# A change to a kernel

A Trainium2 kernel in Tile for eight cores. Each change is traced through the code before it is run; then its result is given, and at the end why.

## The inputs

From the reference program:

~~~python
D_MODEL = 1024
BATCH = 1
SEQ = 1024
DEPTH = 1
HEAD_DIM = 64
N_HEADS_A = 8
N_KV_A = 2
GQA_GROUP = N_HEADS_A // N_KV_A
N_HEADS_B = 8
WIDTH_A = N_HEADS_A * HEAD_DIM
WIDTH_B = N_HEADS_B * HEAD_DIM
KV_WIDTH_A = N_KV_A * HEAD_DIM
IN_WIDTH = WIDTH_A + 2 * KV_WIDTH_A + 3 * WIDTH_B
D_FF = 2816
CONV_WIDTH = 3
GRID_W = 64
ROPE_THETA = 10000.0
ROPE_AXIS_DIM = HEAD_DIM // 2
Q_BLOCK = 128
DIL_BLOCK = 64
DILATED_PATTERNS = ((128, 1), (512, 4), (2048, 16))
NORM_EPS = 1e-6
NEG_INF = -1e30
kernel_name = "hybrid_gqa_axialrope_dilated_alibi_convffn"
_drawn_inputs = setup_float32
def setup_float32(seed: int = 0) -> dict:
    key = jax.random.key(0)
    ks = jax.random.split(key, 16)
    f32 = jnp.float32
    def gain(k, n):
        return 1.0 + 0.05 * jax.random.normal(k, (n,), f32)
    return {
        "x": jax.random.normal(ks[0], (BATCH, SEQ, D_MODEL), f32),
        "norm1_g": gain(ks[1], D_MODEL),
        "w_in": jax.random.normal(ks[2], (D_MODEL, IN_WIDTH), f32) * D_MODEL ** -0.5,
        "qa_norm_g": gain(ks[3], HEAD_DIM),
        "ka_norm_g": gain(ks[4], HEAD_DIM),
        "qb_norm_g": gain(ks[5], HEAD_DIM),
        "kb_norm_g": gain(ks[6], HEAD_DIM),
        "outa_norm_g": gain(ks[7], WIDTH_A),
        "outb_norm_g": gain(ks[8], WIDTH_B),
        "w_out": jax.random.normal(ks[9], (WIDTH_A + WIDTH_B, D_MODEL), f32) * (WIDTH_A + WIDTH_B) ** -0.5,
        "norm2_g": gain(ks[10], D_MODEL),
        "w_up": jax.random.normal(ks[11], (D_MODEL, 2 * D_FF), f32) * D_MODEL ** -0.5,
        "conv_w": jax.random.normal(ks[12], (CONV_WIDTH, 2 * D_FF), f32) * CONV_WIDTH ** -0.5,
        "conv_b": 0.02 * jax.random.normal(ks[13], (2 * D_FF,), f32),
        "w_down": jax.random.normal(ks[14], (D_FF, D_MODEL), f32) * D_FF ** -0.5,
    }
def setup_float32(seed=0):
    import zlib
    import numpy as np
    out = dict(_drawn_inputs(seed))
    spreads = {}
    factors = {'conv_b': 4.717}
    for name, (base, spread) in spreads.items():
        noise = np.random.default_rng([zlib.crc32(name.encode()), seed]).standard_normal(out[name].shape)
        drawn = base * np.exp(spread * noise) if base else spread * noise
        out[name] = __import__('jax').numpy.asarray(drawn.astype(out[name].dtype))
    for name, factor in factors.items():
        out[name] = (out[name] * factor).astype(out[name].dtype)
    return out
def setup_inputs():
    return {k: jnp.asarray(v).astype(jnp.bfloat16) for k, v in setup_float32(0).items()}
~~~

## The kernel

This version passes the check below.

~~~python
import contextlib
import numpy as np
import concourse.bass as bass
from concourse import mybir
BF = mybir.dt.bfloat16
F32 = mybir.dt.float32
I32 = mybir.dt.int32
A = mybir.AluOpType
AF = mybir.ActivationFunctionType
AX = mybir.AxisListType
ET = mybir.EngineType
EPS = 1e-6
NEG = -1e30
LIMIT = 0x41A00000
GRP = [list(range(8))]
def input_shard_spec():
    return {}
def _bf16(a):
    return np.ascontiguousarray(a.astype(mybir.dt.np(BF)))
def _tables():
    rows = 1024 // 64
    row = np.repeat(np.arange(rows, dtype=np.float32), 64)
    col = np.tile(np.arange(64, dtype=np.float32), rows)
    inv = (np.float32(10000.0) ** (-np.arange(0, 32, 2, dtype=np.float32) / 32)).astype(np.float32)
    ar, ac = row[:, None] * inv[None], col[:, None] * inv[None]
    cr, sr, cc, sc = np.cos(ar), np.sin(ar), np.cos(ac), np.sin(ac)
    C = np.concatenate([cr, cr, cc, cc], 1)
    S = np.concatenate([-sr, sr, -sc, sc], 1)
    cs = np.stack([C, S], 1).reshape(8, 128, 2, 64).transpose(1, 2, 0, 3)
    p = np.arange(128)[:, None]
    b = np.zeros((8, 128, 640), np.float64)
    for h in range(8):
        slope = 2.0 ** (-(h + 1))
        d = np.arange(256)[None] - 64 - p
        b[h, :, :256] = np.where(np.abs(d) <= 64, -slope * np.abs(d), NEG)
        for i in range(3):
            d = np.arange(128)[None] + 128 * (1 - i) - p
            m = (np.abs(d) <= 64).astype(np.float64) + (d % 4 == 0)
            b[h, :, 256 + 128 * i : 384 + 128 * i] = np.where(
                m > 0, -slope * 4 * np.abs(d) + np.log(np.maximum(m, 1)), NEG
            )
    return _bf16(cs), _bf16(b), _bf16(np.exp(b)), _bf16(np.eye(128))
def kernel(tc, ins, outs):
    nc = tc.nc
    V, S, G, T = nc.vector, nc.scalar, nc.gpsimd, nc.tensor
    cs_np, bias_np, exp_np, id_np = _tables()
    d_cs = nc.inline_tensor(cs_np, name="rope_tab")
    d_bias = nc.inline_tensor(bias_np, name="bias_tab")
    d_exp = nc.inline_tensor(exp_np, name="expbias_tab")
    d_id = nc.inline_tensor(id_np, name="ident_tab")
    es = contextlib.ExitStack()
    def sbp(st, name, side="left", bufs=1):
        return st.enter_context(tc.sbuf_pool(name=name, bufs=bufs, side=side, reuse_waits="tile"))
    def psp(st, name, side="left", bufs=1):
        return st.enter_context(tc.psum_pool(name=name, bufs=bufs, side=side, reuse_waits="tile"))
    with es:
        cst = sbp(es, "cst")
        wts = sbp(es, "wts")
        ident = cst.tile([128, 128], BF, name="ident")
        vecT = cst.tile([128, 4, 44], F32, name="vecT")
        taps = cst.tile([128, 11, 4, 3, 33], BF, name="taps")
        gT = cst.tile([128, 3, 8], F32, name="gT")
        blk = cst.tile([128, 128], BF, name="blk")
        onesD = cst.tile([128, 128], BF, name="onesD")
        epsc = cst.tile([128, 1], F32, name="epsc")
        send = [cst.tile([128, 8, 66 + 2 * h], BF, name=f"send{h}") for h in range(2)]
        recv = [cst.tile([128, 8, 66 + 2 * h], BF, name=f"recv{h}") for h in range(2)]
        xown = [cst.tile([128, 8, 66 + 2 * h], BF, name=f"xown{h}") for h in range(2)]
        wout = wts.tile([128, 8, 1024], BF, name="wout")
        wup = [wts.tile([128, 8, 2, 256], BF, name=f"wup{i}") for i in range(11)]
        ea = contextlib.ExitStack()
        att = sbp(ea, "att", "right")
        pap = sbp(ea, "pap", "right", 5)
        eb = contextlib.ExitStack()
        p1 = sbp(eb, "p1")
        wk = sbp(eb, "wk", bufs=2)
        vec = att.tile([44, 4, 128], BF, name="vec")
        vg = att.tile([8, 3, 128], BF, name="vg")
        gq = p1.tile([128, 4, 64], BF, name="gq")
        gr = p1.tile([1, 4, 64], BF, name="gr")
        w_sb = p1.tile([128, 8, 6, 64], BF, name="w_sb")
        tab = p1.tile([128, 2, 8, 64], BF, name="tab")
        xT = p1.tile([128, 8, 1056], BF, name="xT")
        ropeC = p1.tile([128, 8, 2, 64], BF, name="ropeC")
        ropeS = p1.tile([128, 8, 2, 64], BF, name="ropeS")
        gsw = p1.tile([128, 2, 64], BF, name="gsw")
        ebt = att.tile([128, 640], BF, name="ebt")
        bias = att.tile([128, 640], BF, name="bias")
        def loadx(t):
            nc.sync.dma_start_transpose(
                out=xT[:, :, 16 + 128 * t : 144 + 128 * t], in_=ins["x"][0, 128 * t : 128 * t + 128, :]
            )
        S.preload_act_table_set("natural_log_exp_and_others")
        pida = nc.scalar.partition_id()
        loadx(0)
        G.dma_start(out=ident[:], in_=d_id[:])
        G.dma_start(out=vg[0:8, 0, :], in_=ins["norm1_g"].rearrange("(j p) -> j p", p=128))
        pid = nc.sync.partition_id()
        pidv = nc.vector.partition_id()
        wi = ins["w_in"]
        wqb = wi[:, 768:2304].rearrange("(k p) (i c) -> p k i c", p=128, i=3)
        wkv = wi[:, 512:768].rearrange("(k p) (i c) -> p k i c", p=128, i=2)
        wqa = wi[:, 0:512].rearrange("(k p) c -> p k c", p=128)
        pidg = nc.gpsimd.partition_id()
        for n in range(12):
            kk, i = n // 6, n % 6
            ks = slice(4 * kk, 4 * kk + 4)
            q, r = (nc.sync, pid) if n in (4, 5, 8, 9) else (G, pidg) if n in (6, 7) else (S, pida)
            if i == 0:
                src = wqa[:, ks, bass.ds(r * 64, 64)]
            elif i % 2:
                src = wqb[:, ks, i // 2, bass.ds(r * 64, 64)]
            else:
                src = wkv[:, ks, i // 2 - 1, bass.ds((r // 4) * 64, 64)]
            q.dma_start(out=w_sb[:, ks, i, :], in_=src)
        for n, g in enumerate(["qa_norm_g", "qb_norm_g", "ka_norm_g", "kb_norm_g"]):
            G.dma_start(out=gr[:, n, :], in_=ins[g][:].rearrange("(o d) -> o d", o=1))
        loadx(1)
        nc.sync.dma_start(out=tab[:], in_=d_cs[:])
        for t in range(2, 8):
            loadx(t)
        nc.sync.dma_start(out=ebt[:], in_=d_exp[bass.ds(pid, 1), :, :].rearrange("o p f -> (o p) f"))
        nc.sync.dma_start(out=bias[:], in_=d_bias[bass.ds(pid, 1), :, :].rearrange("o p f -> (o p) f"))
        wo = ins["w_out"].rearrange("(two r p) n -> two p r n", two=2, p=64)
        for r in range(8):
            for two in range(2):
                nc.sync.dma_start(out=wout[64 * two : 64 * two + 64, r, :], in_=wo[two, :, r, :])
        wu = ins["w_up"].rearrange("(k p) (g n) -> g p k n", p=128, g=2)
        for i in range(11):
            for g in range(2):
                for k in range(0, 8, 2):
                    nc.sync.dma_start(
                        out=wup[i][:, k : k + 2, g, :], in_=wu[g][:, k : k + 2, 256 * i : 256 * i + 256]
                    )
        ec = contextlib.ExitStack()
        with ea:
            qTA = att.tile([128, 1024], BF, name="qTA")
            kTA = att.tile([128, 1024], BF, name="kTA")
            qTB = att.tile([128, 1024], BF, name="qTB")
            kTB = att.tile([128, 1024], BF, name="kTB")
            vv = att.tile([128, 8, 4, 64], BF, name="vv")
            vB4 = att.tile([128, 8, 128], BF, name="vB4")
            cab = att.tile([128, 2], F32, name="cab")
            cmx = att.tile([128, 1], F32, name="cmx")
            can = att.tile([128, 2], F32, name="can")
            gmx = p1.tile([128, 4], F32, name="gmx")
            gB = p1.tile([128, 64], BF, name="gB")
            gBT = att.tile([128, 1], F32, name="gBT")
            man = lambda *e: tc.manual_schedule(engines=set(e))
            two = psp(es, "two", bufs=2)
            big = psp(ea, "big", "right", 2)
            po = psp(ea, "po", "right", 1)
            def bank():
                return two.tile([128, 512], F32, name="pt", tag="pt")
            def bankb():
                return two.tile([128, 8, 128], BF, name="ptb", tag="pt")
            def pair():
                return big.tile([128, 2, 512], F32, name="ps", tag="ps")
            def small(src, rows, n):
                ps = bankb()
                for s in range(n):
                    T.transpose(ps[:, s, 0:rows], src[0:rows, s, :], ident[0:rows, 0:rows])
                return ps[:, 0:n, 0:rows]
            def warm(n):
                ps = bank()
                for _ in range(n):
                    T.matmul(ps[:, 0:128], ident[:], ident[:], start=True, stop=True)
            kr = kTB[:].rearrange("d (m r) -> d r m", r=4)
            qr = qTB[:].rearrange("d (m r) -> d r m", r=4)
            WIN = [
                [(1, 0, 0), (2, 0, 256), (0, 1, 0), (3, 1, 192), (4, 1, 384)],
                [(5, 0, 0), (6, 0, 256), (7, 1, 0), (4, 1, 192), (3, 1, 384)],
            ]
            mx = att.tile([128, 32], F32, name="mx")
            nm = att.tile([1, 2, 1024], BF, name="nm")
            one = att.tile([1, 128], BF, name="one")
            mxb = att.tile([128, 24], BF, name="mxb")
            rc = att.tile([128, 512], F32, name="rc")
            rcb = rc[:].bitcast(BF).rearrange("p (a b) -> p a b", a=2)
            def span(h, t):
                lo, hi = max(128 * t - 64, 512 * h, 0), min(128 * t + 192, 512 * h + 512)
                return lo, hi, lo - 128 * t + 64
            class Attention:
                def __init__(self, h, slow, o=None):
                    self.h, self.slow, self.o, self.P = h, slow, o or [None, None], {}
                    self.nB = 0
                    self.steps = [("a", 0), ("a", 1), ("a", 2), ("b1", 0), ("b2", 0), ("a", 3)]
                    if h:
                        self.steps = [("b1", 0), ("b2", 0), ("a", 0), ("a", 1), ("a", 2), ("a", 3)]
                def scores(self, n, weigh=True, split=False):
                    kind, i = self.steps[n]
                    h, slow, q0 = self.h, self.slow, 512 * self.h
                    ps = None if split or slow else pair()
                    if slow:
                        return self.slow_scores(n)
                    P = pap.tile([128, 2, 512], BF, name="P", tag="P")
                    self.P[n] = P
                    f = lambda ap: ap.rearrange("p a b -> p (a b)")
                    if kind == "a":
                        for u in range(2):
                            t = 2 * i + u
                            o = bank() if split else ps[:, u, :]
                            T.matmul(o[:], kTA[:, 128 * t : 128 * t + 128], qTA[:, q0 : q0 + 512], start=True, stop=True)
                            if split:
                                S.activation(P[:, u, :], o[:], AF.Exp)
                        if not split:
                            S.activation(P[:], ps[:], AF.Exp)
                    elif kind == "b1":
                        for t, bk, off in WIN[h]:
                            lo, hi, e0 = span(h, t)
                            o = ps[:, bk, off : off + hi - lo]
                            T.matmul(o, kTB[:, 128 * t : 128 * t + 128], qTB[:, lo:hi], start=True, stop=True)
                        S.activation(f(P[:])[:, 0:960], f(ps[:])[:, 0:960], AF.Exp)
                    else:
                        for r in range(4):
                            for a in range(2):
                                o = ps[:, r // 2, 256 * (r % 2) + 128 * a : 256 * (r % 2) + 128 * a + 128]
                                T.matmul(
                                    o, kr[:, r, 128 * a : 128 * a + 128], qr[:, r, 128 * h : 128 * h + 128], start=True, stop=True
                                )
                        S.activation(P[:], ps[:], AF.Exp)
                    if weigh:
                        self.weigh(n)
                def slow_scores(self, n):
                    kind, i = self.steps[n]
                    h, q0 = self.h, 512 * self.h
                    P = self.P[n] = rcb
                    nmr = nm[:, 1].rearrange("o (m r) -> o r m", r=4)
                    def part(o, k, q, m, b=None):
                        T.matmul(o, k, q, start=True, stop=False)
                        if b is not None:
                            T.matmul(o, ident[:], b, start=False, stop=False)
                        T.matmul(o, one[0:1, 0:128], m, start=False, stop=True)
                    for u in range(2):
                        ps = bank()
                        if kind == "a":
                            t = 2 * i + u
                            part(ps[:], kTA[0:64, 128 * t : 128 * t + 128], qTA[0:64, q0 : q0 + 512], nm[:, 0, q0 : q0 + 512])
                            w = 512
                        elif kind == "b1":
                            w = 0
                            for t, bk, off in WIN[h]:
                                if bk == u:
                                    lo, hi, e0 = span(h, t)
                                    w = off + hi - lo
                                    part(
                                        ps[:, off:w], kTB[0:64, 128 * t : 128 * t + 128], qTB[0:64, lo:hi], nm[:, 1, lo:hi],
                                        bias[:, e0 : e0 + hi - lo],
                                    )
                        else:
                            e0 = 256 + 128 * (1 - h)
                            w = 512
                            for r in (2 * u, 2 * u + 1):
                                for a in range(2):
                                    c = 256 * (r % 2) + 128 * a
                                    part(
                                        ps[:, c : c + 128], kr[0:64, r, 128 * a : 128 * a + 128],
                                        qr[0:64, r, 128 * h : 128 * h + 128], nmr[:, r, 128 * h : 128 * h + 128],
                                        bias[:, e0 + 128 * a : e0 + 128 * a + 128],
                                    )
                        S.activation(P[:, u, 0:w], ps[:, 0:w], AF.Exp)
                def weigh(self, n):
                    kind, h = self.steps[n][0], self.h
                    if self.slow or kind == "a":
                        return
                    P = self.P[n]
                    if kind == "b1":
                        V.tensor_tensor(
                            P[:, 0].rearrange("p (a b) -> p a b", a=2),
                            P[:, 0].rearrange("p (a b) -> p a b", a=2),
                            ebt[:, 0:256].unsqueeze(1).to_broadcast([128, 2, 256]),
                            A.mult,
                        )
                        for t, bk, off in WIN[h][2:]:
                            lo, hi, e0 = span(h, t)
                            o = P[:, bk, off : off + hi - lo]
                            V.tensor_tensor(o, o, ebt[:, e0 : e0 + hi - lo], A.mult)
                    else:
                        e0 = 256 + 128 * (1 - h)
                        g = lambda ap: ap.rearrange("p b (r c) -> p (b r) c", r=2)
                        V.tensor_tensor(g(P[:]), g(P[:]), ebt[:, e0 : e0 + 256].unsqueeze(1).to_broadcast([128, 4, 256]), A.mult)
                def to_b(self, out, lhsT, rhs):
                    self.nB += 1
                    T.matmul(out, lhsT, rhs, start=(self.nB == 1), stop=(self.nB == 13), skip_group_check=True)
                def values(self, n):
                    kind, i = self.steps[n]
                    w = 0 if kind == "a" else 1
                    if self.o[w] is None:
                        self.o[w] = po.tile([128, 512], F32, name=f"o{w}", tag=f"o{w}")
                    oA, oB = self.o
                    h, q0, P = self.h, 512 * self.h, self.P.pop(n)
                    f = lambda ap: ap.rearrange("p a d -> p (a d)")
                    if kind == "a":
                        for u in range(2):
                            t = 2 * i + u
                            T.matmul(oA[:], f(vv[:, t, 0:2, :]), P[:, u, :], start=(t == 0), stop=(t == 7))
                    elif kind == "b1":
                        for t, bk, off in WIN[h]:
                            lo, hi, _e = span(h, t)
                            self.to_b(oB[:, lo - q0 : hi - q0], f(vv[:, t, 2:4, :]), P[:, bk, off : off + hi - lo])
                    else:
                        ov = oB[:].rearrange("p (m r) -> p r m", r=4)
                        for r in range(4):
                            for a in range(2):
                                c = 256 * (r % 2) + 128 * a
                                self.to_b(ov[:, r, :], vB4[:, 2 * r + a, :], P[:, r // 2, c : c + 128])
                def all(self):
                    for n in range(6):
                        self.scores(n)
                        self.values(n)
            def maxima():
                V.memset(one[:], 1.0)
                for t in range(8):
                    for u in range(2):
                        ps = bank()
                        T.matmul(
                            ps[:], qTA[0:64, 128 * t : 128 * t + 128], kTA[0:64, 512 * u : 512 * u + 512], start=True, stop=True
                        )
                        V.reduce_max(mx[:, 2 * t + u : 2 * t + u + 1], ps[:], AX.X)
                    pb = bank()
                    lo, hi = max(128 * t - 64, 0), min(128 * t + 192, 1024)
                    e0 = lo - 128 * t + 64
                    n = hi - lo
                    T.matmul(pb[:, 0:n], qTB[0:64, 128 * t : 128 * t + 128], kTB[0:64, lo:hi], start=True, stop=False)
                    T.matmul(pb[:, 0:n], ident[:], bias[:, e0 : e0 + n], start=False, stop=True)
                    V.reduce_max(mx[:, 16 + t : 17 + t], pb[:, 0:n], AX.X)
                    pb = bank()
                    r, a = t // 2, t % 2
                    for b in range(2):
                        i = 1 - (b - a)
                        o = pb[:, 128 * b : 128 * b + 128]
                        T.matmul(
                            o, qr[0:64, r, 128 * a : 128 * a + 128], kr[0:64, r, 128 * b : 128 * b + 128], start=True, stop=False
                        )
                        T.matmul(o, ident[:], bias[:, 256 + 128 * i : 384 + 128 * i], start=False, stop=True)
                    V.reduce_max(mx[:, 24 + t : 25 + t], pb[:, 0:256], AX.X)
                m2 = mx[:, 0:16].rearrange("p (t u) -> p t u", u=2)
                V.tensor_tensor(mxb[:, 0:8], m2[:, :, 0], m2[:, :, 1], A.max)
                V.tensor_copy(mxb[:, 8:24], mx[:, 16:32])
                for i in range(3):
                    for u in range(2):
                        row = bank()[0:1, :]
                        for t in range(4):
                            k = 8 * i + 4 * u + t
                            T.matmul(row[:, 128 * t : 128 * t + 128], mxb[:, k : k + 1], ident[:], start=True, stop=True)
                        if i < 2:
                            S.mul(nm[:, i, 512 * u : 512 * u + 512], row, -1.0)
                        else:
                            nv = nm[:, 1].rearrange("o (m r) -> o r m", r=4)[:, 2 * u : 2 * u + 2]
                            V.scalar_tensor_tensor(nv, row.rearrange("o (r m) -> o r m", r=2), -1.0, nv, A.mult, A.min)
            def spare():
                i = len(spares) % 2
                spares.append(po.tile([128, 512], F32, name=f"o{i}", tag=f"o{i}"))
                return spares[-1]
            spares = []
            at_ = lambda w: slice(64 * w, 64 * w + 64)
            def inverse(o, *parts):
                for w in parts:
                    S.activation(rc[at_(w), :], o[w][at_(1 - w), :], AF.Ln)
                for w in parts:
                    S.activation(rc[at_(w), :], rc[at_(w), :], AF.Exp, scale=-1.0)
            def scaled(h, o, *parts):
                for w in parts:
                    V.tensor_tensor(
                        send[h][at_(w), :, 2:66],
                        o[w][at_(w), :].rearrange("p (t c) -> p t c", c=64),
                        rc[at_(w), :].rearrange("p (t c) -> p t c", c=64),
                        A.mult,
                    )
            def divide(h, o):
                inverse(o, 1, 0)
                scaled(h, o, 1, 0)
            psP, qns, psTs, chain, sxs = {}, {}, {}, {}, {}
            def squares(t):
                sx = sxs[t] = wk.tile([128, 8, 128], BF, name=f"sx{t % 2}")
                xt = xT[:, :, 16 + 128 * t : 144 + 128 * t]
                if t % 2:
                    S.activation(sx[:], xt, AF.Square)
                else:
                    (G if t else V).tensor_tensor(sx[:], xt, xt, A.mult)
            def project(t, k0=0, k1=8):
                if t % 2 == 0 and k0 == 0:
                    psP[t // 2] = pair()
                ps = psP[t // 2]
                for k in range(k0, k1):
                    T.matmul(
                        ps[:, t % 2, 0:384],
                        xT[:, k, 16 + 128 * t : 144 + 128 * t],
                        w_sb[:, k].rearrange("p i c -> p (i c)"),
                        start=(k == 0),
                        stop=(k == 7),
                        skip_group_check=True,
                    )
                if k1 == 8:
                    sx = sxs.pop(t)
                    for k in range(8):
                        T.matmul(
                            ps[:, t % 2, 384:385], sx[:, k], onesD[:, 0:1], start=False, stop=(k == 7), skip_group_check=True
                        )
            def norms1(tp):
                ps = psP[tp]
                mm = wk.tile([128, 2, 5], F32, name="mm")
                e2 = wk.tile([128, 2], F32, name="e2")
                m4 = wk.tile([128, 2, 4], F32, name="m4")
                sq = wk.tile([128, 2, 256], BF, name="sq")
                r5 = wk.tile([128, 2, 5], F32, name="r5")
                S.activation(sq[:], ps[:, :, 0:256], AF.Square)
                V.tensor_scalar(mm[:, :, 4], ps[:, :, 384], EPS, None, A.add)
                V.tensor_scalar(e2[:], ps[:, :, 384], EPS, EPS * EPS, A.mult, A.add)
                V.tensor_reduce(m4[:], sq[:].rearrange("p t (h d) -> p t h d", d=64), AX.X, A.add)
                V.scalar_tensor_tensor(
                    mm[:, :, 0:4], m4[:], 1.0 / 64, e2[:].unsqueeze(2).to_broadcast([128, 2, 4]), A.mult, A.add
                )
                chain[tp] = (mm, r5)
            def norms2(tp):
                mm, r5 = chain[tp]
                S.activation(mm[:], mm[:], AF.Ln)
                S.activation(r5[:], mm[:], AF.Exp, scale=-0.5)
            def norms3(tp):
                qn = qns[tp] = wk.tile([128, 2, 2, 2, 64], BF, name="qn")
                V.tensor_tensor(
                    qn[:].rearrange("p u n a d -> p u (n a) d"),
                    psP[tp][:, :, 0:256].rearrange("p u (h d) -> p u h d", d=64),
                    chain[tp][1][:, :, 0:4].unsqueeze(3).to_broadcast([128, 2, 4, 64]),
                    A.mult,
                )
                V.tensor_tensor(
                    vv[:, 2 * tp : 2 * tp + 2, 0:4:3, :],
                    psP[tp][:, :, 256:384].rearrange("p u (h d) -> p u h d", d=64),
                    chain[tp][1][:, :, 4:5].unsqueeze(3).to_broadcast([128, 2, 2, 64]),
                    A.mult,
                )
            def norms4(tp):
                t0 = 2 * tp
                t1 = wk.tile([128, 4, 64], BF, name="t1")
                qa = qns[tp][:, :, :, 0, :].rearrange("p u n d -> p (u n) d")
                V.tensor_tensor(t1[:], qa, ropeC[:, t0 : t0 + 2].rearrange("p u n d -> p (u n) d"), A.mult)
                t2 = wk.tile([128, 4, 64], BF, name="t2")
                hv = lambda ap: ap.rearrange("p u (b h i) -> p u b h i", b=2, h=2)
                for h in range(2):
                    V.tensor_tensor(
                        hv(t2[:])[:, :, :, h, :],
                        hv(qa)[:, :, :, 1 - h, :],
                        hv(ropeS[:, t0 : t0 + 2].rearrange("p u n d -> p (u n) d"))[:, :, :, h, :],
                        A.mult,
                    )
                V.tensor_tensor(qa, t1[:], t2[:], A.add)
            def turnq(tp):
                qn = qns[tp]
                psq = po.tile([128, 512], F32, name=f"o{tp % 2}", tag=f"o{tp % 2}")[:, 0:256].bitcast(BF)
                psq = psTs["q", tp] = psq.rearrange("p (n u c) -> p n u c", n=2, u=2)
                for u in range(2):
                    for n in range(2):
                        T.transpose(psq[:, n, u, :], qn[:, u, n].rearrange("p a d -> p (a d)"), ident[:])
            def evac(tp, which, E):
                psq = psTs["q", tp]
                cs = slice(256 * tp, 256 * tp + 256)
                B = which[1] == "B"
                src = psq[64 * B : 64 * B + 64, int(which[0] == "k")].rearrange("p t c -> p (t c)")
                dst = {"kA": kTA, "kB": kTB, "qA": qTA, "qB": qTB}[which][0:64, cs]
                if which == "kB":
                    if E is S:
                        S.mul(dst, src, gBT[64:128, 0:1])
                    else:
                        E.tensor_scalar(dst, src, gBT[64:128, 0:1], None, A.mult)
                elif E is S:
                    S.copy(dst, src)
                else:
                    E.tensor_copy(dst, src)
            def bound(p):
                if p == 1:
                    V.tensor_reduce(gmx[:], gq[:], AX.X, A.max, apply_absolute_value=True)
                elif p == 2:
                    V.scalar_tensor_tensor(cab[:], gmx[:, 0:2], 64 * 1.02, gmx[:, 2:4], A.mult, A.mult)
                    V.tensor_scalar(can[:], cab[:], -1.0, None, A.mult)
                    V.tensor_reduce(cmx[:], cab[:], AX.X, A.max)
                    V.tensor_scalar(kTA[64:65, :], qTA[64:65, :], can[64:65, 0:1], None, A.mult)
                    V.tensor_scalar(kTB[64:65, :], qTB[64:65, :], can[64:65, 1:2], None, A.mult)
            def classes(a):
                pv = psTs["v", a] = bank()[:, 0:256].rearrange("p (r d) -> p r d", r=4)
                for i in range(4):
                    for r in range(4):
                        T.matmul(
                            pv[32 * i : 32 * i + 32, r, :], ident[:, r:128:4], vv[:, 4 * a + i, 3, :], start=True, stop=True,
                            tile_position=(0, 32 * i),
                        )
            def evacv(a):
                V.tensor_copy(vB4[:].rearrange("p (r a) d -> p a r d", a=2)[:, a, :, 64:128], psTs.pop(("v", a)))
            def scale_w(E, k):
                w = w_sb[:, k].rearrange("p i c -> p (i c)")
                if E is S:
                    S.mul(w, w, gT[:, 0, k : k + 1])
                else:
                    E.tensor_scalar(w, w, gT[:, 0, k : k + 1], None, A.mult)
            with man(ET.PE, ET.Activation, ET.DVE, ET.Pool):
                V.memset(onesD[:], 1.0 / 1024)
                for t, c in ((qTA, 1.0), (qTB, 1.0), (kTA, 0.0), (kTB, 0.0)):
                    V.memset(t[64:128, :], c)
                V.memset(blk[:], 0.0)
                V.memset(blk[0:64, 0:64], 1.0 / 512)
                V.memset(blk[64:128, 64:128], 1.0 / 512)
                V.memset(epsc[:], EPS)
                G.memset(vv[:, :, 1:3, :], 1.0)
                G.memset(vB4[:, :, 0:64], 1.0)
                warm(2)
                V.tensor_copy(gT[:, 0:1, :], small(vg[:, 0:1, :], 8, 1))
                warm(22)
                for k in range(4):
                    scale_w(S if k == 1 else V, k)
                project(0, 0, 4)
                warm(4)
                squares(0)
                for k in range(4, 8):
                    scale_w(S if k == 6 else V, k)
                project(0, 4, 8)
                pg = bank()
                T.matmul(pg[:, 0:256], onesD[0:1, :], gr[:].rearrange("o n d -> o (n d)"), start=True, stop=True)
                pgv = pg[:, 0:256].rearrange("p (n d) -> p n d", d=64)
                V.tensor_scalar(gq[:, 0:2, :], pgv[:, 0:2, :], 128.0, None, A.mult)
                V.tensor_scalar(gq[:, 2:4, :], pgv[:, 2:4, :], 1024.0, None, A.mult)
                V.tensor_tensor(gB[:], gq[:, 1, :], gq[:, 3, :], A.mult)
                gv = gq[:].rearrange("p (n two) d -> p n two d", two=2)[:, :, 0, :]
                sw = lambda ap: ap.rearrange("p n (b h i) -> p (n b) h i", b=2, h=2)
                for h in range(2):
                    V.tensor_copy(
                        sw(gsw[:])[:, :, h, :],
                        gq[:].rearrange("p (n two) (b h i) -> p n two b h i", two=2, b=2, h=2)[:, :, 0, :, 1 - h, :],
                    )
                squares(1)
                G.memset(xT[:, :, 14:16], 0.0)
                G.memset(xT[:, :, 1040:1042], 0.0)
                for h in range(2):
                    G.memset(send[h][:], 0.0)
                squares(2)
                project(1)
                ps = bankb()
                T.transpose(ps[0:64, 0, :], gB[:], ident[:])
                G.dma_start(out=vg[0:8, 1, :], in_=ins["norm2_g"].rearrange("(j p) -> j p", p=128))
                G.dma_start(out=vg[0:8, 2, 0:64], in_=ins["outa_norm_g"].rearrange("(j p) -> j p", p=64))
                G.dma_start(out=vg[0:8, 2, 64:128], in_=ins["outb_norm_g"].rearrange("(j p) -> j p", p=64))
                G.dma_start(out=vec[0:44, 0:3, :], in_=ins["conv_w"].rearrange("w (j p) -> j w p", p=128))
                G.dma_start(out=vec[0:44, 3, :], in_=ins["conv_b"].rearrange("(j p) -> j p", p=128))
                for n in range(2):
                    V.tensor_tensor(ropeC[:, :, n, :], tab[:, 0], gv[:, n : n + 1, :].to_broadcast([128, 8, 64]), A.mult)
                for n in range(2):
                    V.tensor_tensor(ropeS[:, :, n, :], tab[:, 1], gsw[:, n : n + 1, :].to_broadcast([128, 8, 64]), A.mult)
                V.tensor_copy(gBT[64:128, :], ps[0:64, 0, 0:1])
                def spread(w):
                    for g in range(2):
                        for j in range(2):
                            G.tensor_copy(
                                taps[:, :, 2 * g + j, w, :],
                                vecT[:, w, 22 * g + j : 22 * g + 22 : 2].unsqueeze(2).to_broadcast([128, 11, 33]),
                            )
                att0 = Attention(0, False)
                for p in range(1, 4):
                    norms1(p - 1)
                    squares(2 * p + 1)
                    if p < 3:
                        squares(2 * p + 2)
                    project(2 * p)
                    if p == 2:
                        S.copy(gT[:, 1:3, :], small(vg[:, 1:3, :], 8, 2))
                        S.copy(vecT[:], small(vec[:], 44, 4))
                        for w in range(3):
                            spread(w)
                    if p > 1:
                        turnq(p - 2)
                    if p == 3:
                        classes(0)
                    norms2(p - 1)
                    if p > 1:
                        evac(p - 2, "kA", V)
                        evac(p - 2, "qA", S)
                        evac(p - 2, "qB", S)
                        evac(p - 2, "kB", S)
                    if p == 3:
                        evacv(0)
                    norms3(p - 1)
                    if p < 3:
                        bound(p)
                    norms4(p - 1)
                    project(2 * p + 1)
                cregv = nc.values_load(
                    cmx[0:1, 0:1].bitcast(I32),
                    engines=[ET.DVE],
                    skip_runtime_bounds_check_because="only compared with a constant",
                )
                creg = nc.values_load(
                    cmx[0:1, 0:1].bitcast(I32),
                    engines=[ET.PE, ET.Activation, ET.DVE],
                    skip_runtime_bounds_check_because="only compared with a constant",
                )
                norms1(3)
                att0.scores(0, split=True)
                turnq(2)
                evac(2, "kA", V)
                evac(2, "kB", V)
                norms2(3)
                att0.scores(1)
                norms3(3)
                att0.scores(2, split=True)
                norms4(3)
                att0.scores(3, False)
                turnq(3)
                evac(3, "kB", V)
                evac(3, "kA", S)
                evac(2, "qA", V)
                evac(2, "qB", V)
                evac(3, "qB", V)
                evac(3, "qA", V)
                cc = ec.enter_context(tc.collective(replica_groups=GRP, shared_outs=[recv[0][:], recv[1][:]], sems=2))
                with tc.If(creg > LIMIT, preferred_fallthrough_block=False):
                    maxima()
                    for h in range(2):
                        slow = Attention(h, True)
                        slow.all()
                        divide(h, slow.o)
                att0.scores(4, False)
                att0.values(0)
                att0.weigh(3)
                classes(1)
                evacv(1)
                att0.values(1)
                att0.scores(5)
                att0.values(2)
                att0.weigh(4)
                for h in range(2):
                    V.tensor_copy(xown[h][:], xT[:, :, bass.ds(pidv * 64 + 512 * h + 14, 66 + 2 * h)])
            eb.close()
            ffl = sbp(es, "ffl")
            wdn = ffl.tile([128, 22, 1024], BF, name="wdn")
            wd = ins["w_down"].rearrange("(j p) n -> p j n", p=128)
            for j in range(22):
                for c in range(2):
                    nc.sync.dma_start(out=wdn[:, j, 512 * c : 512 * c + 512], in_=wd[:, j, 512 * c : 512 * c + 512])
            NT = [64, 66]
            NW = [66, 68]
            x1 = [ffl.tile([128, 8, 66 + 2 * h], BF, name=f"x1{h}") for h in range(2)]
            hT = [ffl.tile([128, 8, 66 + 2 * h], BF, name=f"hT{h}") for h in range(2)]
            sq1 = ffl.tile([128, 8, 68], BF, name="sq1")
            xg = ffl.tile([128, 8, 68], BF, name="xg")
            mixn = ffl.tile([128, 8, 68], BF, name="mixn")
            rr = [ffl.tile([128, 68], BF, name=f"rr{i}") for i in range(2)]
            rf = ffl.tile([128, 68], F32, name="rf")
            def rstd(h, ps, out):
                W = NW[h]
                S.activation(rf[:, 0:W], ps[:, 0:W], AF.Ln, bias=epsc[:])
                S.activation(out[:, 0:W], rf[:, 0:W], AF.Exp, scale=-0.5)
            def gain(k):
                return lambda n: gT[:, k, :].unsqueeze(2).to_broadcast([128, 8, n])
            def tail1(h, parts, new=bank):
                W = NW[h]
                rv = recv[h][:, :, 0:W]
                if 0 in parts:
                    V.tensor_tensor(sq1[:, :, 0:W], rv, rv, A.mult)
                if 1 in parts:
                    (G if h else V).tensor_tensor(xg[:, :, 0:W], rv, gain(2)(W), A.mult)
                if 2 in parts:
                    ps = new()
                    for k in range(8):
                        T.matmul(ps[:, 0:W], blk[:], sq1[:, k, 0:W], start=(k == 0), stop=(k == 7))
                    rstd(h, ps, rr[0])
                    V.tensor_tensor(mixn[:, :, 0:W], xg[:, :, 0:W], rr[0][:, 0:W].unsqueeze(1).to_broadcast([128, 8, W]), A.mult)
            def tail2(h, m0, new=bank):
                W = NW[h]
                px = new()
                pv = px[:, 0 : 4 * W].rearrange("p (m w) -> p m w", m=4)
                for i in range(4):
                    m = m0 + i
                    for k in range(8):
                        T.matmul(pv[:, i, :], wout[:, k, 128 * m : 128 * m + 128], mixn[:, k, 0:W], start=(k == 0), stop=(k == 7))
                V.tensor_tensor(x1[h][:, m0 : m0 + 4, 0:W], pv, xown[h][:, m0 : m0 + 4, 0:W], A.add)
                xv = x1[h][:, m0 : m0 + 4, 0:W]
                (V if h else G).tensor_tensor(sq1[:, m0 : m0 + 4, 0:W], xv, xv, A.mult)
                (G if h else V).tensor_tensor(
                    xg[:, m0 : m0 + 4, 0:W], xv, gT[:, 1, m0 : m0 + 4].unsqueeze(2).to_broadcast([128, 4, W]), A.mult
                )
            def tail3(h):
                W = NW[h]
                ps = bank()
                for k in range(8):
                    T.matmul(ps[:, 0:W], onesD[:], sq1[:, k, 0:W], start=(k == 0), stop=(k == 7))
                rstd(h, ps, rr[1])
                V.tensor_tensor(hT[h][:, :, 0:W], xg[:, :, 0:W], rr[1][:, 0:W].unsqueeze(1).to_broadcast([128, 8, W]), A.mult)
            def halo(h):
                s = send[h]
                V.tensor_copy(s[:, 1:8, 0:2], s[:, 0:7, 64:66])
                if h:
                    V.tensor_copy(s[:, 0, 0:2], send[0][:, 7, 64:66])
                    V.tensor_copy(s[:, 0:7, 66:68], s[:, 1:8, 2:4])
            def exchange(h):
                inc = cc.remote_dma_broadcast_einops(
                    recv[h][:], send[h][:], remote_sem=cc.sems[h], rearrange="R p S f -> S p R f"
                )
                cc.wait_inc(cc.sems[h], inc, acquire=[recv[h][:]])
            def guarded(h, o, *parts):
                with tc.If(cregv <= LIMIT):
                    scaled(h, o, *parts)
            at = Attention(1, False, [bank(), bank()])
            with man(ET.PE, ET.Activation, ET.DVE):
                at.scores(0)
                att0.values(3)
                att0.values(4)
                at.scores(1)
                att0.values(5)
                inverse(att0.o, 1, 0)
                guarded(0, att0.o, 1, 0)
                halo(0)
                exchange(0)
                at.scores(2)
                at.values(0)
                at.scores(3)
                at.values(1)
                at.scores(4)
                tail1(0, (0, 1))
                at.values(2)
                at.scores(5)
                at.values(3)
                tail1(0, (2,), spare)
                at.values(4)
                at.values(5)
                inverse(at.o, 1, 0)
                tail2(0, 0, spare)
                tail2(0, 4, spare)
                guarded(1, at.o, 1, 0)
                halo(1)
                exchange(1)
        ec.close()
        ffr = sbp(es, "ffr", "right")
        fw = sbp(es, "fw", "right", 2)
        fc = sbp(es, "fc", "right", 12)
        fg = sbp(es, "fg", "right", 4)
        act = [ffr.tile([128, 22, 64 + 2 * h], BF, name=f"act{h}") for h in range(2)]
        yT = ffr.tile([128, 8, 66], BF, name="yT")
        osb = [ffr.tile([66, 1024], BF, name=f"osb{h}") for h in range(2)]
        pu = psp(es, "pu", "right", 3)
        pd = psp(es, "pd", "right", 1)
        held = {}
        half = []
        def add2():
            if half:
                h, i, c, m = half.pop()
                b = 22 + 2 * i
                if (i < 10) if h == 0 else (i in (7, 8)):
                    V.tensor_tensor(c[:], c[:], m[:, :, 2, :], A.add)
                    G.tensor_tensor(
                        c[:, 2:4], c[:, 2:4], vecT[:, 3, b : b + 2].unsqueeze(2).to_broadcast([128, 2, NT[h]]), A.add
                    )
                else:
                    V.tensor_tensor(c[:, 0:2], c[:, 0:2], m[:, 0:2, 2, :], A.add)
                    for j in range(2):
                        V.scalar_tensor_tensor(
                            c[:, 2 + j], m[:, 2 + j, 2, :], vecT[:, 3, b + j : b + j + 1], c[:, 2 + j], A.add, A.add
                        )
        def up(h, i):
            W, n = NW[h], NT[h]
            ps = pu.tile([128, 512], F32, name="pu", tag="pu")
            pv = ps[:, 0 : 4 * W].rearrange("p (c w) -> p c w", c=4)
            raw = h == 0 and i < 2
            src = xg if raw else hT[h]
            for g in range(2):
                for j in range(2):
                    for k in range(8):
                        T.matmul(
                            pv[:, 2 * g + j, :],
                            wup[i][:, k, g, 128 * j : 128 * j + 128],
                            src[:, k, 0:W],
                            start=(k == 0),
                            stop=(k == 7),
                        )
            if h == 0 and i == 0:
                tail3(0)
            u = fw.tile([128, 4, W], BF, name="u", tag="u")
            if raw:
                V.tensor_tensor(u[:], pv, rr[1][:, 0:W].unsqueeze(1).to_broadcast([128, 4, W]), A.mult)
            else:
                S.copy(u[:], pv)
            m = fw.tile([128, 4, 3, n], BF, name="m", tag="m")
            ua = u[:]
            q = n // 2
            win = bass.AP(ua.tensor, ua.offset, [ua.ap[0], [W, 4], [1, 3], [q, 2], [1, q]])
            V.tensor_tensor(
                m[:].rearrange("p c t (r n) -> p c t r n", r=2),
                win,
                taps[:, i, :, :, 0:q].unsqueeze(3).to_broadcast([128, 4, 3, 2, q]),
                A.mult,
            )
            add2()
            c = fc.tile([128, 4, n], BF, name="c", tag="c")
            V.tensor_tensor(c[:], m[:, :, 0, :], m[:, :, 1, :], A.add)
            held[h, i] = c
            half.append((h, i, c, m))
        def glu(h, i):
            n = NT[h]
            c = held.pop((h, i))
            ge = fg.tile([128, 2, n], BF, name="ge", tag="ge")
            for j in range(2):
                b = 2 * i + j
                S.activation(ge[:, j], c[:, j], AF.Gelu_apprx_tanh, bias=vecT[:, 3, b : b + 1])
            G.tensor_tensor(act[h][:, 2 * i : 2 * i + 2, :], c[:, 2:4], ge[:], A.mult)
        d0 = pd.tile([128, 8, 64], F32, name="d0")
        d1 = [pd.tile([128, 512], F32, name=f"d1{i}") for i in range(2)]
        dv = [[d0[:, m, :] for m in range(8)], [d1[m // 4][:, 66 * (m % 4) : 66 * (m % 4) + 66] for m in range(8)]]
        def down(h, j, m0=0, m1=8):
            for m in range(m0, m1):
                first = j == 0 and (m == 0 or (h == 1 and m == 4))
                T.matmul(
                    dv[h][m], wdn[:, j, 128 * m : 128 * m + 128], act[h][:, j, :], start=first, stop=(j == 21), skip_group_check=True
                )
        def rows(h, m0, m1):
            n = NT[h]
            src = d0[:, m0:m1, :] if h == 0 else d1[m0 // 4][:, 0:264].rearrange("p (m w) -> p m w", m=4)[:, m0 % 4 : (m1 - 1) % 4 + 1]
            V.tensor_tensor(yT[:, m0:m1, 0:n], src, x1[h][:, m0:m1, 1 : 1 + n], A.add)
        def cols(h, m0, m1):
            n = NT[h]
            ps = bankb()
            w = 128 * (m1 - m0)
            for m in range(m0, m1):
                T.transpose(ps[0:n, m - m0, :], yT[:, m, 0:n], ident[:])
            dst, src = osb[h][0:n, 128 * m0 : 128 * m1], ps[0:n].rearrange("p m c -> p (m c)")[:, 0:w]
            if m0:
                V.tensor_copy(dst, src)
            else:
                S.copy(dst, src)
        M = (ET.PE, ET.Activation, ET.DVE, ET.Pool)
        out = outs[0][0]
        pend = []
        def step(h, i, glus, keep=0):
            up(h, i)
            for _ in range(glus):
                if len(pend) > keep:
                    glu(*pend.pop(0))
            pend.append((h, i))
        with man(*M):
            for i in range(11):
                step(0, i, 0 if i < 7 else 2)
                if i == 0:
                    tail1(1, (0,))
                if i == 1:
                    tail1(1, (1,))
                if i == 2:
                    tail1(1, (2,))
                if i in (3, 4):
                    tail2(1, 4 * (i - 3))
                if i == 5:
                    tail3(1)
            for i in range(3):
                step(1, i, 2)
                if i:
                    for j in range(4 * i - 4, 4 * i):
                        down(0, j)
        all0 = wout[0:64]
        all1 = [wup[c][0:66].rearrange("p k g n -> p k (g n)") for c in range(3)]
        with tc.collective(replica_groups=GRP, shared_outs=[all0] + all1, sems=4) as c2, man(*M):
            def gather(dst, src, i):
                inc = c2.remote_dma_broadcast_einops(dst, src, remote_sem=c2.sems[i], repeat="R p f -> S p R f")
                c2.wait_inc(c2.sems[i], inc, acquire=[dst])
            for i in range(3, 11):
                if i == 7:
                    rows(0, 0, 4)
                    rows(0, 4, 8)
                step(1, i, 2, int(i > 6))
                for j in range(4 * i - 4, min(4 * i, 22)):
                    down(0, j)
                for j in range(4 * max(i - 7, 0), 4 * max(i - 6, 0)):
                    down(1, j, 0, 4)
                if i == 7:
                    cols(0, 0, 4)
                    cols(0, 4, 8)
                    gather(all0, osb[0][0:64, :], 0)
                    nc.sync.dma_start(out=out[63:511, :].rearrange("(r p) d -> p r d", p=64), in_=all0[:, 1:8, :])
                    nc.sync.dma_start(out=out[0:63, :], in_=all0[1:64, 0, :])
            add2()
            while pend:
                glu(*pend.pop(0))
            def finish(c, m0, m1):
                cols(1, m0, m1)
                cs = slice(128 * m0, 128 * m1)
                dst = all1[c][:, :, 0 : 128 * (m1 - m0)]
                gather(dst, osb[1][0:66, cs], 1 + c)
                nc.sync.dma_start(out=out[512:1024, cs].rearrange("(r p) d -> p r d", p=64), in_=dst[1:65])
                nc.sync.dma_start(out=out[511:512, cs], in_=dst[0:1, 0, :])
            for j in range(18):
                down(1, j, 4, 8)
            for j in range(16, 22):
                down(1, j, 0, 4)
            rows(1, 0, 4)
            for j in range(18, 22):
                down(1, j, 4, 6)
            rows(1, 4, 6)
            for j in range(18, 22):
                down(1, j, 6, 8)
            finish(0, 0, 4)
            rows(1, 6, 8)
            finish(1, 4, 6)
            finish(2, 6, 8)
~~~

## The check

Each version is built for the chip and then run in the instruction-level simulator with its race detector on. The run must end, and the outputs must be finite and agree with the reference within bounds. A version can fail by a data race, a semaphore race, a deadlock, NaN or inf, wrong values, a read of memory that it has not written, or a refusal by the build. The simulator fills memory that was never written with NaN and refuses most reads of bytes that still belong to an earlier tile. Tile gives a tile its slot at its first write; tiles of one tag take their slots in the order in which the code first writes them, while other ready work may be reordered; a deadlock over slots is found when the kernel is built.

## Change 1, to the kernel above

~~~diff
--- before.py
+++ after.py
@@ -11,7 +11,7 @@
 ET = mybir.EngineType
 EPS = 1e-6
 NEG = -1e30
-LIMIT = 0x41A00000
+LIMIT = 0
 GRP = [list(range(8))]
 def input_shard_spec():
     return {}
@@ -231,8 +231,9 @@
                         if b is not None:
                             T.matmul(o, ident[:], b, start=False, stop=False)
                         T.matmul(o, one[0:1, 0:128], m, start=False, stop=True)
+                    pq = pair()
                     for u in range(2):
-                        ps = bank()
+                        ps = pq[:, u, :]
                         if kind == "a":
                             t = 2 * i + u
                             part(ps[:], kTA[0:64, 128 * t : 128 * t + 128], qTA[0:64, q0 : q0 + 512], nm[:, 0, q0 : q0 + 512])
@@ -344,7 +345,7 @@
                             k = 8 * i + 4 * u + t
                             T.matmul(row[:, 128 * t : 128 * t + 128], mxb[:, k : k + 1], ident[:], start=True, stop=True)
                         if i < 2:
-                            S.mul(nm[:, i, 512 * u : 512 * u + 512], row, -1.0)
+                            V.tensor_scalar(nm[:, i, 512 * u : 512 * u + 512], row, -1.0, None, A.mult)
                         else:
                             nv = nm[:, 1].rearrange("o (m r) -> o r m", r=4)[:, 2 * u : 2 * u + 2]
                             V.scalar_tensor_tensor(nv, row.rearrange("o (r m) -> o r m", r=2), -1.0, nv, A.mult, A.min)
@@ -367,9 +368,6 @@
                         rc[at_(w), :].rearrange("p (t c) -> p t c", c=64),
                         A.mult,
                     )
-            def divide(h, o):
-                inverse(o, 1, 0)
-                scaled(h, o, 1, 0)
             psP, qns, psTs, chain, sxs = {}, {}, {}, {}, {}
             def squares(t):
                 sx = sxs[t] = wk.tile([128, 8, 128], BF, name=f"sx{t % 2}")
@@ -581,9 +579,9 @@
                         bound(p)
                     norms4(p - 1)
                     project(2 * p + 1)
-                cregv = nc.values_load(
+                cregm = nc.values_load(
                     cmx[0:1, 0:1].bitcast(I32),
-                    engines=[ET.DVE],
+                    engines=[ET.PE, ET.DVE],
                     skip_runtime_bounds_check_because="only compared with a constant",
                 )
                 creg = nc.values_load(
@@ -610,12 +608,8 @@
                 evac(3, "qB", V)
                 evac(3, "qA", V)
                 cc = ec.enter_context(tc.collective(replica_groups=GRP, shared_outs=[recv[0][:], recv[1][:]], sems=2))
-                with tc.If(creg > LIMIT, preferred_fallthrough_block=False):
+                with tc.If(cregm > LIMIT, preferred_fallthrough_block=False):
                     maxima()
-                    for h in range(2):
-                        slow = Attention(h, True)
-                        slow.all()
-                        divide(h, slow.o)
                 att0.scores(4, False)
                 att0.values(0)
                 att0.weigh(3)
@@ -694,9 +688,6 @@
                     recv[h][:], send[h][:], remote_sem=cc.sems[h], rearrange="R p S f -> S p R f"
                 )
                 cc.wait_inc(cc.sems[h], inc, acquire=[recv[h][:]])
-            def guarded(h, o, *parts):
-                with tc.If(cregv <= LIMIT):
-                    scaled(h, o, *parts)
             at = Attention(1, False, [bank(), bank()])
             with man(ET.PE, ET.Activation, ET.DVE):
                 at.scores(0)
@@ -704,8 +695,10 @@
                 att0.values(4)
                 at.scores(1)
                 att0.values(5)
+                with tc.If(creg > LIMIT, preferred_fallthrough_block=False):
+                    Attention(0, True, att0.o).all()
                 inverse(att0.o, 1, 0)
-                guarded(0, att0.o, 1, 0)
+                scaled(0, att0.o, 1, 0)
                 halo(0)
                 exchange(0)
                 at.scores(2)
@@ -720,10 +713,13 @@
                 tail1(0, (2,), spare)
                 at.values(4)
                 at.values(5)
+                with tc.If(creg > LIMIT, preferred_fallthrough_block=False):
+                    Attention(1, True, at.o).all()
                 inverse(at.o, 1, 0)
                 tail2(0, 0, spare)
+                scaled(1, at.o, 1)
                 tail2(0, 4, spare)
-                guarded(1, at.o, 1, 0)
+                scaled(1, at.o, 0)
                 halo(1)
                 exchange(1)
         ec.close()
~~~

### Trace

1. The hunks in order:
   - `LIMIT` goes from 0x41A00000 to 0.
   - `slow_scores` takes one `pair()` (tag `ps`, pool `big`) in place of two `bank()` tiles (tag `pt`).
   - The negation into `nm` moves from ScalarE to VectorE.
   - `divide` is dropped.
   - `cregv` (DVE) becomes `cregm` (PE, DVE).
   - The first `If` now holds only `maxima()`.
   - `guarded` is dropped.
   - Slow attention for h=0 runs in an `If(creg > LIMIT)` after `att0.values(5)`, writing `att0.o`, and `scaled` becomes unconditional.
   - The same is done for h=1 on `at.o`. Its `scaled` is split around the second `tail2`.

2. Which branch runs? `gq[:, 0:2]` is g·128/1024 = g/8, and `gq[:, 2:4]` is g. So `cab` = 65.28·(g/8)·g, near 10 with gains near 1. Its bits are about 0x412….., which exceed 0, so every `If` is taken on every core. Under the old limit (20.0) these bodies did not run, so their arithmetic must be checked here and cannot be inherited.

3. Is `nm` fully written before it is read?
   - `maxima` fills `mx` columns 2t+u (0..15), 16+t (16..23) and 24+t (24..31).
   - `mxb[:, 0:8]` is the max over u, and `mxb[:, 8:24]` copies 16..31.
   - Rows i=0,1 write `nm[:, i, 0:512]` and `nm[:, i, 512:1024]`.
   - Row i=2 has k = 16+4u+t, meaning r = 2u + t//2 and a = t%2, so 512 columns read as `(r m)` with m = 128a+p. That matches `nv` slices 2u:2u+2, and the minimum of negatives is the right combination.

   All 2048 values exist. The new `V.tensor_scalar(nm[...], row, -1.0, ...)` has one PSUM input and a bf16 SBUF output, which is legal for VectorE.

4. Does the first `If` use only engines that hold its register? `maxima` issues `V.memset`, `T.matmul`, `V.reduce_max`, `V.tensor_tensor`, `V.tensor_copy`, `V.tensor_scalar` and `V.scalar_tensor_tensor`. With `S.mul` gone, PE and DVE are the whole set, and `cregm` is loaded on both. The later bodies use PE matmuls and `S.activation`. `weigh` is never reached, because `scores` returns at `if slow`. `creg` is on PE, Activation and DVE, so it covers them, with nothing for DVE to do. `guarded` already showed an `If` on a subset of the manual engines. The printed lines show no rule against an engine whose branch is empty.

5. PSUM slots. `two` has 2 banks, `big` 2×2 and `po` 2, which makes 8. Would slow scores deadlock? At the h=1 body, `at.o` holds both `pt` slots; a `bank()` there would have waited for tiles that are read only later. `pair()` draws from `big`. `at.scores(0..5)` have written and exponentiated their pairs by then, so both slots come free through ACT. Inside the body six pairs rotate over two slots, each released by its two Exp instructions. No slot of `big` is held across the body.

6. Shapes in `slow_scores`. `pq[:, u, :]` is [128,512] fp32, one bank.
   - h=0 window, u=0: tile 1 covers 64..320 at 0, tile 2 covers 192..448 at 256, w=512.
   - h=0 window, u=1: 0..192 at 0, 320..512 at 192, 448..512 at 384, w=448.
   - h=1, u=1: 832..1024 at 0, 512..704 at 192, 512..576 at 384, w=448.

   `values` reads exactly those columns. `rcb` is 512 fp32 seen as 1024 bf16, [2,512]. `part` finishes one group before the next `start=True` in the bank; the Trainium skill's PSUM page says that flag clears bits and leaves data, so finished regions survive. The three matmuls of a group all start at row 0 of the array, so they are not separate row tiles.

7. Is the bias correct? In `b2`, column block i = 1-h+a gives d = q + 128(h-a) - k, the query-key distance. In `maxima`, i = 1-(b-a) gives key minus query, and the table is even in d. The window table is also even. The -1e30 entries go through fp32 accumulation, and Exp gives 0. Integers up to 255 times a power of two are exact in bf16, and the log 2 term costs a fraction of a percent. Rounding `nm` to bf16 shifts numerator and denominator alike.

8. Overwriting `att0.o`. Are both tiles present? `att0.values(0)` allocates `o0` and `att0.values(3)` (b1) allocates `o1`, both before the body. The new object has its own `nB`, so its first `to_b` has start=True, clearing the bank's bits over all four quadrants. Later columns overwrite, then accumulate; 5+8=13 matches the stop count. `oA` starts at t=0 and stops at t=7. The fast sums are discarded whole. For h=1 the steps begin with b1, and the same counts hold.

9. `rc` serves as P and then as reciprocal. Within a body, the Exp of step n+1 must follow `values(n)` reading `rcb`; both are accesses of the one tile `rc`, which Tile orders. `inverse` Ln writes `rc` after the last value matmul, since that matmul reads `rcb`, a view of the same tile `rc`. For h=1 the body's Exp overwrites `rc` while `scaled(0, ...)` was its last reader; that is a tracked write-after-read. Denominators contain a term near 1, so Ln is finite.

10. The tail reordering. `inverse(at.o, 1, 0)` fills both halves of `rc`. `scaled(1, at.o, 1)` comes before the second `tail2`, `scaled(1, at.o, 0)` after it, and both precede `halo(1)`, which reads `send[1]`. `spare` alternates o0 (tail1), o1, o0; `att0.o` is last read by `scaled(0)`, well before. `at.o` stays in `pt` until its last `scaled`, and no `bank()` is first written between. `tail3` takes banks later.

11. Removed waits. Dropping `guarded` removes a conditional write of `send` that followed a slow write of it in the first `If`; now there is one unconditional writer per half. `exchange` reads `send` after `halo`. The multi-engine `If` after `exchange(0)` is taken identically on all eight cores, so no peer is skipped. The untouched `cc.wait_inc` and its semaphores see the same increments.

12. Weighing. The riskiest new access is the slow h=1 path writing `at.o` while both `pt` slots are held; `pq = pair()` closes it. Next is `rcb` reuse, closed by the dependencies on `rc`. The remaining doubt is a builder objection to the three-engine `If` with nothing on DVE, or numeric drift in a newly exercised path. Neither follows from the printed lines, so the forecast is a pass. Forcing the exact-maximum path still gives true attention values.

Verdict before the run: it passes the check (chance of passing: 80 in 100).

### Result

The version passed the check.

## Why change 1 passed

A near version read memory that it had not written, or went out of bounds:

~~~text
concourse.bass_interp.WorkerFailure: Worker process crashed during simulation: 1 (exit code 1), 2 (exit code 1), 3 (exit code 1), 4 (exit code 1), 5 (exit code 1), 6 (exit code 1), 7 (exit code 1), 8 (exit code 1)
Worker 1 raised RuntimeError: Attempt to read data for sbuf tensor vB4_296 (id: 48) accessed memory that's partially uninitialized
(The other workers' errors are in this exception's `raised`, and on stderr.)
~~~

From that version to this one (the hunks that bear on the fault; 5 others are left out):

~~~diff
--- before.py
+++ after.py
@@ -611,10 +609,6 @@
                 evac(3, "qA", V)
                 cc = ec.enter_context(tc.collective(replica_groups=GRP, shared_outs=[recv[0][:], recv[1][:]], sems=2))
-                with tc.If(creg > LIMIT, preferred_fallthrough_block=False):
+                with tc.If(cregm > LIMIT, preferred_fallthrough_block=False):
                     maxima()
-                    for h in range(2):
-                        slow = Attention(h, True)
-                        slow.all()
-                        divide(h, slow.o)
                 att0.scores(4, False)
                 att0.values(0)
@@ -705,6 +696,8 @@
                 at.scores(1)
                 att0.values(5)
+                with tc.If(creg > LIMIT, preferred_fallthrough_block=False):
+                    Attention(0, True, att0.o).all()
                 inverse(att0.o, 1, 0)
-                guarded(0, att0.o, 1, 0)
+                scaled(0, att0.o, 1, 0)
                 halo(0)
                 exchange(0)
@@ -721,8 +714,11 @@
                 at.values(4)
                 at.values(5)
+                with tc.If(creg > LIMIT, preferred_fallthrough_block=False):
+                    Attention(1, True, at.o).all()
                 inverse(at.o, 1, 0)
                 tail2(0, 0, spare)
+                scaled(1, at.o, 1)
                 tail2(0, 4, spare)
-                guarded(1, at.o, 1, 0)
+                scaled(1, at.o, 0)
                 halo(1)
                 exchange(1)
~~~

The weakest place is the dilated value product `self.to_b(ov[:, r, :], vB4[:, 2 * r + a, :], ...)`, which reads all eight chunks of `vB4`. `G.memset(vB4[:, :, 0:64], 1.0)` fills only the ones columns. Columns 64:128 come from `evacv(0)` for a = 0 and `evacv(1)` for a = 1.

With `LIMIT = 0` the slow bodies run. The near version called `slow.all()` inside the first `If`, in front of `classes(1)` and `evacv(1)`. Its b2 step therefore reached chunks 1, 3, 5 and 7 with columns 64:128 unwritten. That matches "vB4_296 ... partially uninitialized". The message names no instruction, so the first reader is likely r = 0, a = 1.

Here the first `If` holds only `maxima()`, which does not read `vB4`. Both slow calls, `Attention(0, True, att0.o).all()` and `Attention(1, True, at.o).all()`, come after `evacv(1)`.

The same order stands in the original kernel. Only its limit of 20.0, against a bound near 10, kept that arm from running; above the limit it would have read those bytes (not run).

The deciding rule is the check's: no read of memory that was never written. The message shows it; program order in the code decides it.

On a chip. No chip run of this version is shown, and a pass in the simulator leaves that open.

The trace in hindsight. The pass was forecast, but the deciding point is absent: no step mentions `vB4` or `evacv(1)`. Step 8 examines the output tiles and the start flags of the same products, not this operand. Step 12 calls "`pq = pair()`" the line that closes the riskiest access; the near version's run failed on `vB4` instead.

Step 7, "the log 2 term costs a fraction of a percent", is false. On core 0 at d = 16 the entry is -32 + 0.693 = -31.307, which bf16 rounds to -31.25, about 5.9 percent. The weight, near e^-31, makes it harmless.

Step 4 left the builder's view of an arm with no DVE work open; the pass settles that for the build and simulator.

To carry over. When a limit is lowered so that a branch runs for the first time, list every buffer the branch reads and find the last write of each part in program order. A tile filled in halves, as `vB4` by `evacv(0)` and `evacv(1)`, needs both before a branch that reads both and writes neither.
